# A change to a kernel

A Trainium2 kernel in raw Bass. Each change is traced through the code before it is run; then its result is given, and at the end why.

## The inputs

From the reference program:

~~~python
D_MODEL = 1024
BATCH = 1
SEQ = 256
DEPTH = 1
DEC_BATCH = 1
DEC_SEQ = 1024
PAST_LEN = 128
D_A = 1024
A_CHUNK = 128
A_GROUPS = 8
A_GROUP_DIM = D_A // A_GROUPS
D_B = 1024
B_HEAD_DIM = 128
B_HEADS = D_B // B_HEAD_DIM
B_CHUNK = 16
N_EXPERTS = 16
EXPERT_FF = 1024
CAPACITY_FACTOR = 2
EPS = 1e-6
SPLIT_SIZES = (D_A, D_A, D_B, D_B, D_B, D_B, D_B, D_MODEL, D_MODEL)
D_IN = 2 * D_A + 5 * D_B + 2 * D_MODEL
kernel_name = "hybrid_gmlp_hgrn2_ec_encoder"
_drawn_inputs = setup_inputs
def setup_inputs(seed: int = 0) -> dict:
    key = jax.random.key(seed)
    ks = jax.random.split(key, 20)
    f32 = jnp.float32
    def nrm(k, shape, scale):
        return jax.random.normal(k, shape, f32) * scale
    return {
        'x_prompt': nrm(ks[0], (BATCH, SEQ, D_MODEL), 1.0),
        'x_sample': nrm(ks[1], (DEC_BATCH, DEC_SEQ, D_MODEL), 1.0),
        'norm1_g': 1.0 + nrm(ks[2], (DEPTH, D_MODEL), 0.02),
        'w_in': nrm(ks[3], (DEPTH, D_MODEL, D_IN), D_MODEL ** -0.5),
        'a_vnorm_g': 1.0 + nrm(ks[4], (DEPTH, D_A), 0.02),
        'a_spatial_w': nrm(ks[5], (DEPTH, A_GROUPS, A_CHUNK, A_CHUNK), A_CHUNK ** -0.5),
        'a_spatial_b': 1.0 + nrm(ks[6], (DEPTH, A_GROUPS, A_CHUNK), 0.02),
        'b_lb_logits': 1.0 + nrm(ks[7], (2, DEPTH, D_B), 0.1),
        'b_onorm_g': 1.0 + nrm(ks[8], (DEPTH, B_HEAD_DIM), 0.02),
        'w_branch_a': nrm(ks[9], (DEPTH, D_A, D_MODEL), D_A ** -0.5),
        'w_branch_b': nrm(ks[10], (DEPTH, D_B, D_MODEL), D_B ** -0.5),
        'w_out': nrm(ks[11], (DEPTH, D_MODEL, D_MODEL), D_MODEL ** -0.5),
        'norm2_g': 1.0 + nrm(ks[12], (DEPTH, D_MODEL), 0.02),
        'w_router': nrm(ks[13], (DEPTH, D_MODEL, N_EXPERTS), D_MODEL ** -0.5),
        'w_exp_gate': nrm(ks[14], (DEPTH, N_EXPERTS, D_MODEL, EXPERT_FF), D_MODEL ** -0.5),
        'w_exp_up': nrm(ks[15], (DEPTH, N_EXPERTS, D_MODEL, EXPERT_FF), D_MODEL ** -0.5),
        'w_exp_down': nrm(ks[16], (DEPTH, N_EXPERTS, EXPERT_FF, D_MODEL), EXPERT_FF ** -0.5),
        'final_g': 1.0 + nrm(ks[17], (D_MODEL,), 0.02),
    }
def setup_inputs(seed=0):
    import zlib
    import numpy as np
    out = dict(_drawn_inputs(seed))
    spreads = {}
    factors = {'a_vnorm_g': 5.754,
     'a_spatial_b': 5.931,
     'b_onorm_g': 4.906,
     'norm2_g': 3.549,
     'final_g': 2.871}
    for name, (base, spread) in spreads.items():
        noise = np.random.default_rng([zlib.crc32(name.encode()), seed]).standard_normal(out[name].shape)
        drawn = base * np.exp(spread * noise) if base else spread * noise
        out[name] = __import__('jax').numpy.asarray(drawn.astype(out[name].dtype))
    for name, factor in factors.items():
        out[name] = (out[name] * factor).astype(out[name].dtype)
    return out
~~~

## The kernel

This version passes the check below. Parts that the changes do not touch are left out, as marked.

~~~python
from contextlib import ExitStack
import concourse.bass as bass
from concourse import mybir
F32 = mybir.dt.float32
F32R = mybir.dt.float32r
U32 = mybir.dt.uint32
I32 = mybir.dt.int32
U8 = mybir.dt.uint8
ALU = mybir.AluOpType
ACT = mybir.ActivationFunctionType
AX = mybir.AxisListType
P = 128
D = 1024
# ... lines 14 to 16 left out
T = T_PROMPT + T_SAMPLE
# ... lines 18 to 20 left out
HEADS = D // P
# ... lines 22 to 26 left out
PART = 320
PARTS = T // PART
LEVELS = 7
CREDIT = 8
COL_U, COL_V, COL_Q, COL_I, COL_ZF, COL_ZB, COL_GO, COL_GA, COL_GB = (j * D for j in range(9))
# ... lines 32 to 59 left out
class WeightStream:
# ... lines 61 to 82 left out
    def split_hi(self, nc, act, r, t):
        rs, s = self.raw_slot[t], self.slot[t]
        n = self.per * r + t - self.back(self.slot, t)
        turn = self.raw_slot.count(rs) * r + self.raw_slot[:t + 1].count(rs)
        act.wait_ge(self.group_done, PARTS * (n + 1 + CREDIT))
        act.wait_ge(self.loaded[rs], 16 * turn)
        nc.scalar.activation(self.hi[s][:], self.raw[rs][:], ACT.Copy).then_inc(self.hi_ready, 1)
    def split_lo(self, nc, pool, r, t):
        rs, s = self.raw_slot[t], self.slot[t]
        pool.wait_ge(self.hi_ready, self.per * r + t + 1 + CREDIT)
        nc.gpsimd.tensor_tensor(self.lo[s][:], self.raw[rs][:], self.hi[s][:].bitcast(F32),
                                ALU.subtract).then_inc(self.lo_ready, 1)
    def multiply(self, nc, pe, r, t, part, x_hi, x_lo):
        g = PARTS * t + part
# ... lines 97 to 99 left out
        pe.wait_ge(self.bank_free[b], PARTS // 2 * self.per * r + g // 2 + CREDIT)
# ... lines 101 to 106 left out
    def result(self, eng, r, t, part):
        g = PARTS * t + part
        eng.wait_ge(self.group_done, PARTS * self.per * r + g + 1 + PARTS * CREDIT)
        return self.out[g % 2][:, 0:PART], self.bank_free[g % 2]
    def moved(self, eng, r, t):
        for b in range(2):
            eng.wait_ge(self.bank_free[b], PARTS // 2 * (self.per * r + t + 1) + CREDIT)
    def pe_credit(self, pe):
        pe.sem_inc(self.group_done, PARTS * CREDIT)
# ... lines 116 to 191 left out
def constants(nc, C, st, b_lb_logits, b_onorm_g, a_vnorm_g):
# ... lines 193 to 196 left out
    C.lb = st.sb("lb", [P, 2, HEADS])
    C.one_minus_lb = st.sb("one_minus_lb", [P, 2, HEADS])
    C.onorm = st.sb("onorm", [P, 1])
    C.vnorm = st.sb("vnorm", [P, GROUPS])
    with Stage(nc, "const") as s:
        logits = s.sb("logits", [P, 2, HEADS])
        top, expo, prob = (s.sb(n, [P, 2, HEADS]) for n in ("top", "expo", "prob"))
# ... lines 204 to 265 left out
def hgrn2(nc, C, w_in, h_hi, h_lo, yb_dram):
    order = (COL_I, COL_Q, COL_ZF, COL_ZB, COL_GO)
    TI, TQ, TZF, TZB, TGO = range(5)
    with Stage(nc, "hg") as st:
        W = WeightStream(st, len(order))
# ... lines 271 to 302 left out
        after = {j: [j] for j in range(STEPS)}
        def sp_round(sp, r):
            for t, c in enumerate(order):
# ... lines 306 to 325 left out
        def act_move(act, r, t, part):
# ... lines 327 to 330 left out
            elif t == TQ:
                nc.scalar.activation(q[:, c], out, ACT.Copy).then_inc(free, 1)
            elif t in (TZF, TZB):
# ... lines 334 to 339 left out
        def dve_project(dve, r):
            every = [x[:].rearrange("p (n two) -> p n two", two=2) for x in (K_odd, K_even, K_rest)]
            odd, even, rest = every
            for z, (f, k, t) in enumerate(((f_f, odd, TZF), (f_b, even, TZB))):
                lb, om = C.lb[:, z, bass.ds(r, 1)], C.one_minus_lb[:, z, bass.ds(r, 1)]
                for b in range(2):
                    dve.wait_ge(W.bank_free[b], PARTS // 2 * (W.per * r + t + 1) + CREDIT)
# ... lines 347 to 354 left out
        def pe_values(pe, r):
            for b in range(2):
                pe.wait_ge(W.bank_free[b], PARTS // 2 * (W.per * r + TI + 1) + CREDIT)
# ... lines 358 to 363 left out
            act.wait_ge(s["gla_step"], STEPS * (r - 1) + OUT + 1 + 2 * STEPS)
            nc.scalar.activation(v[:].rearrange("p (c t) -> p c t", t=P), Gc[:, 0:NT, :], ACT.Copy).then_inc(s["v_ready"], 1)
        def gla_at(g, step):
            return STEPS * g + step + 1 + 2 * STEPS
        def pe_step(pe, g, j):
            base = 3 * (j % 2)
            if j == DIAG:
                pe.wait_ge(s["v_ready"], g + 1)
                pe.wait_ge(s["k_sum_ready"], g + 1)
                for c in range(NT):
                    t = slice(c * P, (c + 1) * P)
                    mm = nc.tensor.matmul(bank_cols(0, c), k_sum[:, t], q[:, t], start=True, stop=True)
            elif j <= LEVELS:
                pe.wait_ge(s["Q_ready"], NQ * g + 2 * j + 2 * NQ)
                if j == 1:
                    pe.wait_ge(s["rt_ready"], g + CREDIT)
                    pe.wait_ge(s["gates_ready"], 6 * (g + 1))
                else:
                    pe.wait_ge(s["K_ready"], LEVELS * g + j - 1 + 2 * LEVELS)
                    pe.wait_ge(s["A_merged"], 8 * g + j - 1)
                b = 1 << (j - 1)
                for c in range(NT):
                    mm = nc.tensor.matmul(bank_cols(base, c), K_at(j)[:, c * P:(c + 1) * P], crossed(Q, T, c * P, P, b),
                                          start=True, stop=True)
            elif j in (KTF, KTB):
                pe.wait_ge(s["A_merged"], 8 * g + j - 1)
                pe.wait_ge(s["K_ready"], LEVELS * g + LEVELS + 2 * LEVELS)
                k = (K_f, K_b)[j == KTB]
                for c in range(NT):
                    mm = nc.tensor.transpose(bank_cols(base, c), k[:, c * P:(c + 1) * P], C.ident[:])
            elif j == STATE:
                pe.wait_ge(s["Kt_ready"], 2 * g + 2)
                for n, (Kt, c) in enumerate([(Kt_f, c) for c in state_f] + [(Kt_b, c) for c in state_b]):
                    t = slice(c * P, (c + 1) * P)
                    mm = nc.tensor.matmul(Gc[:, n, :], Kt[:, t], v[:, t], start=True, stop=True)
            elif j == OUT:
                pe.wait_ge(s["S_ready"], 16 * (g + 1))
                pe.wait_ge(s["A_merged"], 8 * g + 8)
                pe.wait_ge(s["Q_ready"], NQ * g + NQ + 2 * NQ)
                for c in range(NT):
                    t = slice(c * P, (c + 1) * P)
                    terms = [(v[:, t], A[:, t])]
                    if c not in firsts_f:
                        terms.append((S_f[:, c, :], Q_f[:, t]))
                    if c not in firsts_b:
                        terms.append((S_b[:, c, :], Q_b[:, t]))
                    for n, (lhs, rhs) in enumerate(terms):
                        mm = nc.tensor.matmul(bank_cols(0, c), lhs, rhs, start=(n == 0), stop=(n == len(terms) - 1))
            else:
                pe.wait_ge(s["sq_ready"], g + 1)
                for a in range(0, T, 512):
                    z = min(a + 512, T)
                    mm = nc.tensor.matmul(G[:, 3 + a // 512, :, :].rearrange("p c t -> p (c t)")[:, 0:z - a],
                                          C.ones[:], sq[:, a:z], start=True, stop=True)
            mm.then_inc(s["gla_step"], 1)
        def pe_round(pe, r, g, project, gla):
            for t in range(len(order)):
                for part in range(PARTS):
                    if project:
                        W.multiply(nc, pe, r, t, part, h_hi, h_lo)
                    n = PARTS * t + part
                    if gla and n in after:
                        for j in after[n]:
                            pe_step(pe, g, j)
            if project:
                pe_values(pe, r)
        def act_gla(act, g, j):
            if j in (KTF, KTB):
                act.wait_ge(s["gla_step"], gla_at(g, j))
                Kt = (Kt_f, Kt_b)[j == KTB]
                base = 12 * (j % 2)
                if j == KTB:
                    act.wait_ge(s["y_stored"], 16 * (g + CREDIT))
                nc.scalar.activation(Kt[:].rearrange("p (c t) -> p c t", t=P), Gc[:, base:base + NT, :],
                                     ACT.Copy).then_inc(s["Kt_ready"], 1)
            elif j == OUT:
                act.wait_ge(s["gla_step"], gla_at(g, OUT))
                nc.scalar.activation(sq[:].rearrange("p (c t) -> p c t", t=P), Gc[:, 0:NT, :],
                                     ACT.Square).then_inc(s["sq_ready"], 1)
            elif j == ONES:
# ... lines 444 to 456 stand in the diff
                        act_move(act, r, t, part)
                    if gla:
                        for j in after.get(PARTS * t + part, ()):
# ... lines 460 to 474 stand in the diff
                    pool_level(pool, g, j)
        def pool_level(pool, g, j):
            pool.wait_ge(s["K_copied"], LEVELS * g + j)
            if j >= 2:
                pool.wait_ge(s["K_ready"], LEVELS * g + j - 1 + 2 * LEVELS)
            else:
                pool.wait_ge(s["k_sum_ready"], g + 1)
            pool.wait_ge(s["tot_ready"], 2 * (LEVELS * g + j))
            (old, n), (new, _), (rest, _) = quarters(K_at(j), j), quarters(K_at(j + 1), j), quarters(K_rest, j)
            for i in range(n):
                F, tot = ((f_f, tot_f), (f_b, tot_b))[i % 2]
                total = total_of(F, tot, j - 1).rearrange("p (m n) -> p m n", n=n)[:, :, i ^ 1]
                dst = new if i in (0, 3) else rest
                op = nc.gpsimd.tensor_tensor(dst[:, :, i, :], old[:, :, i, :], over(total, 1 << (j - 1)), ALU.mult)
            op.then_inc(s["K_ready"], 1)
        def dve_copy(dve, g, j):
            if j >= 2:
                dve.wait_ge(s["gla_step"], gla_at(g, j - 1))
                dve.wait_ge(s["K_ready"], LEVELS * g + j - 1 + 2 * LEVELS)
                st.stand(dve)
            (new, n), (rest, _) = quarters(K_at(j + 1), j), quarters(K_rest, j)
            c = slice(1, 3) if n == 4 else slice(1, 2)
            nc.vector.tensor_copy(new[:, :, c, :], rest[:, :, c, :]).then_inc(s["K_copied"], 1)
        tot_at = [0]
        for l in range(1, LEVELS + 1):
            tot_at.append(tot_at[-1] + (T >> l))
        def total_of(F, tot, l):
            return F[:] if l == 0 else tot[:, tot_at[l - 1]:tot_at[l]]
        def level_total(F, tot, j):
            return total_of(F, tot, j - 1).rearrange("p (n two) -> p n two", two=2)
        def dve_start(dve, g):
            dve.wait_ge(s["gates_ready"], 6 * (g + 1))
            for b in range(2):
                dve.wait_ge(W.bank_free[b], PARTS // 2 * (W.per * g + TQ + 1) + CREDIT)
            dve.wait_ge(s["gla_step"], gla_at(g - 1, OUT))
            dve.wait_ge(s["rt_ready"], g + CREDIT)
            nc.vector.tensor_tensor(Q_f[:], q[:], f_f[:], ALU.mult).then_inc(s["Q_ready"], 1)
            dve.wait_ge(s["silu_ready"], g + 1)
            nc.vector.tensor_tensor(Q_b[:], q[:], f_b[:], ALU.mult).then_inc(s["Q_ready"], 1)
            for l in range(1, LEVELS + 1):
                if l >= 2:
                    dve.wait_ge(s["tot_ready"], 2 * (LEVELS * g + l - 1))
                for F, tot in ((f_f, tot_f), (f_b, tot_b)):
                    two = level_total(F, tot, l)
                    nc.vector.tensor_tensor(total_of(F, tot, l), two[:, :, 0], two[:, :, 1], ALU.mult).then_inc(s["tot_ready"], 1)
        def dve_merge(dve, g, j):
            if j == DIAG:
                dve.wait_ge(s["A_clear"], 1)
            else:
                dve.wait_ge(s["A_merged"], 8 * g + j)
            dve.wait_ge(s["gla_step"], gla_at(g, j))
            st.stand(dve)
            for out, c0, c1 in spans(3 * (j % 2)):
                n = c1 - c0
                cp = nc.vector.copy_predicated(A[:, c0 * P:c1 * P].rearrange("p (c t) -> p c t", t=P),
                                               C.mask[:, j, :].unsqueeze(1).broadcast_to([P, n, P]), out)
            cp.then_inc(s["A_merged"], 1)
        def dve_level(dve, g, j):
            b = 1 << (j - 1)
            dve.wait_ge(s["gla_step"], gla_at(g, j))
            dve.wait_ge(s["Q_ready"], NQ * g + 2 * j + 2 * NQ)
            for Q, F, tot, side in ((Q_f, f_f, tot_f, 1), (Q_b, f_b, tot_b, 0)):
                total = level_total(F, tot, j)
                half = pairs(Q[:], b)[:, :, side, :]
                nc.vector.tensor_tensor(half, half, over(total[:, :, 1 - side], b), ALU.mult).then_inc(s["Q_ready"], 1)
        def dve_states(dve, g):
            dve.wait_ge(s["gla_step"], gla_at(g, STATE))
            totf, totb = total_of(f_f, tot_f, LEVELS), total_of(f_b, tot_b, LEVELS)
            runs = [(n, c, c + 1, S_f, totf, c in firsts_f) for n, c in enumerate(state_f)]
            runs += [(n + len(state_f), c, c - 1, S_b, totb, c in firsts_b) for n, c in enumerate(state_b)]
            half = len(state_f)
            for i in range(half):
                for n, c, to, S, tot, first in (runs[i], runs[i + half]):
                    done = 2 * i + (S is S_b)
                    if not first:
                        dve.wait_ge(s["S_ready"], 16 * g + done - 1)
                    if first:
                        nc.vector.tensor_copy(S[:, to, :], Gc[:, n, :]).then_inc(s["S_ready"], 1)
                    else:
                        nc.vector.scalar_tensor_tensor(out=S[:, to, :], in0=S[:, c, :], scalar=tot[:, c:c + 1],
                                                       in1=Gc[:, n, :], op0=ALU.mult, op1=ALU.add).then_inc(s["S_ready"], 1)
        def dve_output(dve, g):
            dve.wait_ge(s["silu_ready"], g + 1)
            nc.vector.tensor_scalar(y[:], so[:], C.onorm[:], None, ALU.mult).then_inc(s["so_used"], 1)
            dve.wait_ge(s["rt_ready"], g + 1 + CREDIT)
            nc.vector.reciprocal(rt[:], rt[:]).then_inc(s["y_ready"], 1)
            dve.wait_ge(s["y_ready"], NY * g + 1 + CREDIT)
            dve.wait_ge(s["so_used"], g + 1 + CREDIT)
            nc.vector.tensor_tensor(y[:], y[:], rt[:], ALU.mult).then_inc(s["y_ready"], 1)
            dve.wait_ge(s["y_ready"], NY * g + 2 + CREDIT)
            y3 = y[:].rearrange("p (c t) -> p c t", t=P)
            nc.vector.tensor_tensor(y3, Gc[:, 0:NT, :], y3, ALU.mult).then_inc(s["y_ready"], 1)
        def dve_round(dve, r, g, project, gla):
            if gla:
                dve_start(dve, g)
                for j in range(LEVELS + 1):
                    if j:
                        dve_level(dve, g, j)
                    if j < LEVELS:
                        dve_copy(dve, g, j + 1)
                    dve_merge(dve, g, j)
                dve_states(dve, g)
                dve_output(dve, g)
            if project:
                dve_project(dve, r)
                dve_output_gate(dve, r)
        with st.block() as block:
            @block.sync
            def _(sp):
                sp.sem_inc(s["y_stored"], 16 * CREDIT)
                sp_round(sp, 0)
                with sp.Fori(0, HEADS - 1) as g:
                    sp_round(sp, g + 1)
                    store(sp, g)
                store(sp, HEADS - 1)
                sp.wait_ge(s["y_stored"], 16 * (HEADS + CREDIT))
            @block.scalar
# ... lines 592 to 610 stand in the diff
                pe.sem_inc(s["gla_step"], 2 * STEPS)
                pe.sem_inc(s["v_step"], CREDIT)
                pe_round(pe, 0, None, True, False)
                with pe.Fori(0, HEADS - 1) as g:
                    pe_round(pe, g + 1, g, True, True)
                pe_round(pe, None, HEADS - 1, False, True)
            @block.vector
            def _(dve):
                dve.sem_inc(s["Q_ready"], 2 * NQ)
                dve.sem_inc(s["y_ready"], CREDIT)
                dve.sem_inc(s["so_used"], CREDIT)
                dve_round(dve, 0, None, True, False)
                with dve.Fori(0, HEADS - 1) as g:
                    dve_round(dve, g + 1, g, True, True)
                dve_round(dve, None, HEADS - 1, False, True)
def chunks(ap):
    return ap.rearrange("p (c t) -> p c t", t=P)
def gmlp(nc, C, w_in, w_s, b_s, h_hi, h_lo, ya_dram):
    PER, ROUNDS = 2, GROUPS // 2
    with Stage(nc, "gm") as st:
        W = WeightStream(st, PER)
        v = st.sb("v", [P, GROUPS, T])
        act_out = [st.sb(f"act_out{t}", [P, T]) for t in range(PER)]
        vn = [st.sb(f"vn{t}", [P, T]) for t in range(PER)]
        ya = [st.sb(f"ya{t}", [P, T]) for t in range(PER)]
        sq = ya
        ws = [st.sb(f"ws{t}", [P, P]) for t in range(PER)]
        wsT = [st.sb(f"wsT{t}", [P, P]) for t in range(PER)]
        bias = [st.sb(f"bias{t}", [P, P]) for t in range(PER)]
        ssq = st.sb("ssq", [P, GROUPS, NT])
        var, std, rstd = (st.sb(n, [P, NT]) for n in ("var", "std", "rstd"))
        G = st.ps("G", [P, 6, 4, P])
        Gc = G[:].rearrange("p b c t -> p (b c) t")
        s = {n: st.sem(n) for n in ("v_turned", "v_copied", "v_squared", "v_summed", "var_ready", "std_ready",
                                    "rstd_ready", "vn_ready", "ws_turned", "wsT_ready", "mixed", "mix_scaled",
                                    "ya_ready")}
        ws_loaded = [st.sem(f"ws_loaded{t}") for t in range(PER)]
        bias_loaded = [st.sem(f"bias_loaded{t}") for t in range(PER)]
        ya_stored = [st.sem(f"ya_stored{t}") for t in range(PER)]
        def bank_set(t):
            return Gc[:, 12 * t:12 * t + NT, :], Gc[:, 12 * t + NT, :]
        def pe_turn_v(pe, r, t):
            n = PER * r + t
            W.moved(pe, r, t)
            pe.wait_ge(s["v_copied"], n - 1 + CREDIT)
            out, _ = bank_set(t)
            for c in range(NT):
                mm = nc.tensor.transpose(out[:, c, :], act_out[t][:, c * P:(c + 1) * P], C.ident[:])
            mm.then_inc(s["v_turned"], 1)
        def pe_v_round(pe, r, first):
            for t in range(PER):
                for part in range(PARTS):
                    W.multiply(nc, pe, r, t, part, h_hi, h_lo)
                    if part == 1 and not (first and t == 0):
                        pe_turn_v(pe, *((r, 0) if t == 1 else (r - 1, 1)))
        def act_move(act, r, t):
            for part in range(PARTS):
                out, free = W.result(act, r, t, part)
                nc.scalar.activation(act_out[t][:, part * PART:(part + 1) * PART], out,
                                     ACT.Gelu_apprx_tanh).then_inc(free, 1)
        def act_v_round(act, r):
            for t in range(PER):
                W.split_hi(nc, act, r + t, (t + 1) % PER)
                act.wait_ge(s["v_turned"], PER * r + t - 1 + CREDIT)
                act_move(act, r, t)
        def dve_v_round(dve, r):
            for t in range(PER):
                n = PER * r + t
                dve.wait_ge(s["v_turned"], n + 1 + CREDIT)
                out, _ = bank_set(t)
                nc.vector.tensor_copy(chunks(v[:, bass.ds(n, 1), :].rearrange("p a t -> p (a t)")), out).then_inc(s["v_copied"], 1)
                dve.wait_ge(s["v_squared"], n + 1)
                nc.vector.tensor_reduce(ssq[:, bass.ds(n, 1), :].rearrange("p a c -> p (a c)"), chunks(sq[t][:]),
                                        AX.X, ALU.add).then_inc(s["v_summed"], 1)
        def pool_v_round(pool, r):
            for t in range(PER):
                n = PER * r + t
                pool_split(pool, r + t, (t + 1) % PER)
                pool.wait_ge(s["v_copied"], n + 1 + CREDIT)
                pool.wait_ge(s["v_summed"], n - 1 + CREDIT)
                src = v[:, bass.ds(n, 1), :].rearrange("p a t -> p (a t)")
                nc.gpsimd.tensor_tensor(sq[t][:], src, src, ALU.mult).then_inc(s["v_squared"], 1)
        def pool_split(pool, r, t):
            W.split_lo(nc, pool, r, t)
# ... lines 695 to 710 left out
        def pe_u_round(pe, i):
            for t in range(PER):
                n = PER * i + t
                out, turned = bank_set(t)
                for part in range(PARTS):
# ... lines 716 to 727 left out
        def act_u_round(act, i, last):
            for t in range(PER):
                n = PER * i + t
                if not (last and t == PER - 1):
                    W.split_hi(nc, act, ROUNDS + i + t, (t + 1) % PER)
# ... lines 733 to 754 left out
        with st.block() as block:
            @block.sync
            def _(sp):
                for t in range(PER):
                    sp.sem_inc(ya_stored[t], 16 * CREDIT)
                with sp.Fori(0, ROUNDS) as r:
# ... lines 761 to 763 left out
                with sp.Fori(1, ROUNDS) as i:
# ... lines 765 to 770 left out
            def _(act):
                W.act_credit(act)
                act.sem_inc(s["wsT_ready"], CREDIT)
                W.split_hi(nc, act, 0, 0)
                with act.Fori(0, ROUNDS) as r:
# ... lines 776 to 778 left out
                with act.Fori(0, ROUNDS - 1) as i:
# ... lines 780 to 782 left out
            def _(pool):
                W.pool_credit(pool)
                W.split_lo(nc, pool, 0, 0)
                with pool.Fori(0, ROUNDS) as r:
                    pool_v_round(pool, r)
                with pool.Fori(0, ROUNDS - 1) as i:
# ... lines 789 to 792 left out
            def _(pe):
# ... lines 794 to 797 left out
                with pe.Fori(1, ROUNDS) as r:
                    pe_v_round(pe, r, False)
                pe_turn_v(pe, ROUNDS - 1, 1)
                with pe.Fori(0, ROUNDS) as i:
                    pe_u_round(pe, i)
            @block.vector
            def _(dve):
                for n in ("v_copied", "v_summed", "mix_scaled", "ya_ready"):
                    dve.sem_inc(s[n], CREDIT)
                with dve.Fori(0, ROUNDS) as r:
# ... lines 808 to 815 left out
                with dve.Fori(0, ROUNDS) as i:
# ... lines 817 to 835 left out
def merge(nc, name, w_in, col_gate, w_branch, y_dram, m_in, m_out, h_hi, h_lo):
    PER = 2
    GATE, BRANCH = 0, 1
    with Stage(nc, name) as st:
        W = WeightStream(st, PER)
# ... lines 841 to 850 left out
        def sp_tail(sp, r):
            if adds:
                sp.wait_ge(s["added"], PARTS * (r + 1) + PARTS * CREDIT)
# ... lines 854 to 856 left out
        def sp_prev(sp, r):
            if adds:
                sp.wait_ge(s["added"], PARTS * (r + CREDIT))
                st.stand(sp)
                sp.dma_start(m_prev[:], m_in[bass.ds(r * P, P), :]).then_inc(s["m_prev_loaded"], 16)
        def act_round(act, r, last):
            W.split_hi(nc, act, r, BRANCH)
            W.moved(act, r - 1, BRANCH)
            for part in range(PARTS):
                out, free = W.result(act, r, GATE, part)
                nc.scalar.activation(sg[:, part * PART:(part + 1) * PART], out, ACT.Sigmoid).then_inc(free, 1)
            if not last:
                W.split_hi(nc, act, r + 1, GATE)
        def dve_round(dve, r):
# ... lines 871 to 874 left out
            for part in range(PARTS):
# ... lines 876 to 878 left out
                if adds:
                    W_done = PARTS // 2 * (PER * r + BRANCH) + part // 2 + 1 + CREDIT
                    dve.wait_ge(W.bank_free[(PARTS * BRANCH + part) % 2], W_done)
                    nc.vector.tensor_tensor(m[:, c], m[:, c], m_prev[:, c], ALU.add).then_inc(s["added"], 1)
        with st.block() as block:
            @block.sync
            def _(sp):
# ... lines 886 to 891 left out
                with sp.Fori(1, KC) as r:
# ... lines 893 to 898 left out
            def _(act):
                W.act_credit(act)
                W.split_hi(nc, act, 0, GATE)
                split_rows(nc, st, act=act, S=S)
                with act.Fori(0, KC - 1) as r:
                    act_round(act, r, False)
                act_round(act, KC - 1, True)
            @block.gpsimd
            def _(pool):
                W.pool_credit(pool)
                W.split_lo(nc, pool, 0, GATE)
                split_rows(nc, st, pool=pool, S=S)
                W.split_lo(nc, pool, 0, BRANCH)
                with pool.Fori(1, KC) as r:
                    W.split_lo(nc, pool, r, GATE)
                    W.split_lo(nc, pool, r, BRANCH)
            @block.tensor
            def _(pe):
                W.pe_credit(pe)
                def pe_round(r):
                    for part in range(PARTS):
# ... lines 920 to 922 left out
                    for part in range(PARTS):
                        W.multiply(nc, pe, r, BRANCH, part, y_hi, y_lo)
                with pe.Fori(0, KC) as r:
                    pe_round(r)
            @block.vector
            def _(dve):
                dve.sem_inc(s["added"], PARTS * CREDIT)
# ... lines 930 to 932 left out
                with dve.Fori(0, KC) as r:
                    dve_round(dve, r)
def residual(nc, C, x_prompt, x_sample, w_out, m_dram, x2):
    PER, ROUNDS = 2, KC // 2
    with Stage(nc, "wo") as st:
        W = WeightStream(st, PER)
# ... lines 939 to 952 left out
        def pe_round(pe, r, first):
            for t in range(PER):
                for part in range(PARTS):
# ... lines 956 to 958 left out
        def act_round(act, r, last):
            for t in range(PER):
                if not (last and t == PER - 1):
                    W.split_hi(nc, act, r + t, (t + 1) % PER)
                act.wait_ge(s["turned"], PER * r + t - 1 + CREDIT)
                for part in range(PARTS):
                    out, free = W.result(act, r, t, part)
                    nc.scalar.activation(o[t][:, part * PART:(part + 1) * PART], out, ACT.Copy).then_inc(free, 1)
        with st.block() as block:
            @block.sync
            def _(sp):
# ... lines 970 to 974 left out
                with sp.Fori(1, ROUNDS) as r:
# ... lines 976 to 978 left out
            def _(act):
                W.act_credit(act)
                W.split_hi(nc, act, 0, 0)
# ... lines 982 to 984 left out
                with act.Fori(0, ROUNDS - 1) as r:
                    act_round(act, r, False)
                act_round(act, ROUNDS - 1, True)
            @block.gpsimd
            def _(pool):
                W.pool_credit(pool)
                W.split_lo(nc, pool, 0, 0)
                split_rows(nc, st, pool=pool, S=S)
                W.split_lo(nc, pool, 0, 1)
                with pool.Fori(1, ROUNDS) as r:
                    for t in range(PER):
                        W.split_lo(nc, pool, r, t)
            @block.tensor
            def _(pe):
# ... lines 999 to 1003 left out
                with pe.Fori(1, ROUNDS) as r:
# ... lines 1005 to 1007 left out
            def _(dve):
# ... lines 1009 to 1011 left out
                with dve.Fori(0, ROUNDS) as r:
# ... lines 1013 to 1017 left out
def route(nc, C, norm2_g, w_router, x2, x3, h2, aff):
    with Stage(nc, "rt") as st:
# ... lines 1020 to 1034 left out
        with st.block() as block:
            @block.sync
            def _(sp):
# ... lines 1038 to 1046 left out
                with sp.Fori(0, NT // 2 - 1) as i:
# ... lines 1048 to 1055 left out
            def _(act):
                act.sem_inc(s["hT_ready"], CREDIT)
                act.sem_inc(s["ssq_ready"], CREDIT)
                with act.Fori(0, NT // 2) as i:
# ... lines 1060 to 1079 left out
            def _(pe):
                pe.sem_inc(s["logits_ready"], CREDIT)
                with pe.Fori(0, NT // 2) as i:
# ... lines 1083 to 1102 left out
            def _(dve):
# ... lines 1104 to 1106 left out
                with dve.Fori(0, NT // 2) as i:
# ... lines 1108 to 1131 left out
def experts(nc, C, aff, h2, x3, w_g, w_u, w_d):
# ... lines 1133 to 1154 left out
    with Stage(nc, "ex") as st:
# ... lines 1156 to 1193 left out
        def split_hi(act, e, t):
            p, c = piece_of(t)
            act.wait_ge(loaded[p % RAW], 16 * (2 * e + p // RAW + 1))
            act.wait_ge(s["tile_done"], TILES * e + t - RING + 1 + CR)
            nc.scalar.activation(w_hi[t % RING][:], raw[p % RAW][:, :, c:c + P], ACT.Copy).then_inc(s["w_hi_ready"], 1)
        def split_lo(eng, ops, e, t):
            p, c = piece_of(t)
            eng.wait_ge(s["w_hi_ready"], TILES * e + t + 1)
            ops.tensor_tensor(w_lo[t % RING][:], raw[p % RAW][:, :, c:c + P], w_hi[t % RING][:].bitcast(F32),
                              ALU.subtract).then_inc(lo_done(e, t)[0], 1)
# ... lines 1204 to 1230 left out
        def act_expert(act, e, first, last):
            for t in range(TILES):
                if t == FIRST_DOWN - 1:
                    act_sigmoid(act, e, KC - 1)
                if t + AHEAD < TILES:
                    split_hi(act, e, t + AHEAD)
                elif not last:
                    split_hi(act, e + 1, t + AHEAD - TILES)
# ... lines 1239 to 1276 left out
        def dve_expert(dve, e, first, last):
            for t in range(TILES):
                n = t + DVE_AHEAD
                if n % 2 == 0 and not (last and n >= TILES):
                    split_lo(dve, nc.vector, e + n // TILES, n % TILES)
# ... lines 1282 to 1310 left out
        def pool_expert(pool, e, first, last):
            for t in range(TILES):
                n = t + AHEAD
                if n % 2 and not (last and n >= TILES):
                    split_lo(pool, nc.gpsimd, e + n // TILES, n % TILES)
# ... lines 1316 to 1372 left out
        with st.block() as block:
            @block.sync
            def _(sp):
# ... lines 1376 to 1379 left out
                with sp.Fori(1, NE) as e:
# ... lines 1381 to 1385 left out
            def _(act):
                act.sem_inc(s["y_moved"], CR)
                for t in range(AHEAD):
                    split_hi(act, 0, t)
                act_x(act, 0)
                act_expert(act, 0, True, False)
                with act.Fori(1, NE - 1) as e:
# ... lines 1393 to 1395 left out
            def _(pool):
                nc.gpsimd.tensor_copy(work_s[:], aff[:, T_PROMPT:]).then_inc(s["work_ready"], 1)
                nc.gpsimd.tensor_copy(work_p[:], aff[:, 0:T_PROMPT]).then_inc(s["work_ready"], 1)
                for t in range(1, AHEAD, 2):
                    split_lo(pool, nc.gpsimd, 0, t)
# ... lines 1401 to 1403 left out
                with pool.Fori(1, NE - 1) as e:
# ... lines 1405 to 1408 left out
            def _(pe):
# ... lines 1410 to 1415 left out
                with pe.Fori(1, NE - 1) as e:
# ... lines 1417 to 1419 left out
            def _(dve):
# ... lines 1421 to 1430 left out
                for t in range(0, DVE_AHEAD, 2):
                    split_lo(dve, nc.vector, 0, t)
                dve_x(dve, 0)
                dve_expert(dve, 0, True, False)
                with dve.Fori(1, NE - 1) as e:
# ... lines 1436 to 1524 left out
~~~

## The check

Each version is built for the chip and then run in the instruction-level simulator with its race detector on. The run must end, and the outputs must be finite and agree with the reference within bounds. A version can fail by a data race, a semaphore race, a deadlock, NaN or inf, wrong values, a read of memory that it has not written, or a refusal by the build. The simulator fills memory that was never written with NaN and refuses most reads of bytes that still belong to an earlier tile.

## Change 1, to the kernel above

~~~diff
--- before.py
+++ after.py
@@ -444,13 +444,13 @@
                 act.wait_ge(s["gla_step"], gla_at(g, ONES))
                 nc.scalar.activation(rt[:].rearrange("p (c t) -> p c t", t=P), Gc[:, 12:12 + NT, :], ACT.Sqrt,
                                      bias=C.eps[:], scale=1.0 / P).then_inc(s["rt_ready"], 1)
-        def act_round(act, r, g, project, gla):
-            if project:
-                W.split_hi(nc, act, r, 0)
+        def act_round(act, r, g, project, gla, more):
             for t in range(len(order)):
                 if project:
                     if t + 1 < len(order):
                         W.split_hi(nc, act, r, t + 1)
+                    elif more:
+                        W.split_hi(nc, act, r + 1, 0)
                     act_buffers(act, r, t)
                 for part in range(PARTS):
                     if project:
@@ -460,15 +460,17 @@
                             act_gla(act, g, j)
             if project:
                 act_values(act, r)
-        def pool_round(pool, r, g, project, gla):
+        def pool_round(pool, r, g, project, gla, more):
             levels = list(range(1, LEVELS + 1))
             if gla:
                 pool.wait_ge(s["gates_ready"], 6 * (g + 1))
                 pool.wait_ge(s["gla_step"], gla_at(g - 1, STATE))
                 nc.gpsimd.tensor_tensor(k_sum[:], K_odd[:], K_rest[:], ALU.add).then_inc(s["k_sum_ready"], 1)
             for t in range(len(order)):
-                if project:
-                    W.split_lo(nc, pool, r, t)
+                if project and t + 1 < len(order):
+                    W.split_lo(nc, pool, r, t + 1)
+                elif more:
+                    W.split_lo(nc, pool, r + 1, 0)
                 if not gla:
                     continue
                 for j in levels[2 * t:2 * t + 2]:
@@ -592,19 +594,23 @@
             def _(act):
                 W.act_credit(act)
                 act.sem_inc(s["rt_ready"], CREDIT)
-                act_round(act, 0, None, True, False)
-                with act.Fori(0, HEADS - 1) as g:
-                    act_round(act, g + 1, g, True, True)
-                act_round(act, None, HEADS - 1, False, True)
+                W.split_hi(nc, act, 0, 0)
+                act_round(act, 0, None, True, False, True)
+                with act.Fori(0, HEADS - 2) as g:
+                    act_round(act, g + 1, g, True, True, True)
+                act_round(act, HEADS - 1, HEADS - 2, True, True, False)
+                act_round(act, None, HEADS - 1, False, True, False)
             @block.gpsimd
             def _(pool):
                 W.pool_credit(pool)
                 pool.sem_inc(s["K_ready"], 2 * LEVELS)
                 nc.gpsimd.memset(A[:], 0.0).then_inc(s["A_clear"], 1)
-                pool_round(pool, 0, None, True, False)
-                with pool.Fori(0, HEADS - 1) as g:
-                    pool_round(pool, g + 1, g, True, True)
-                pool_round(pool, None, HEADS - 1, False, True)
+                W.split_lo(nc, pool, 0, 0)
+                pool_round(pool, 0, None, True, False, True)
+                with pool.Fori(0, HEADS - 2) as g:
+                    pool_round(pool, g + 1, g, True, True, True)
+                pool_round(pool, HEADS - 1, HEADS - 2, True, True, False)
+                pool_round(pool, None, HEADS - 1, False, True, False)
             @block.tensor
             def _(pe):
                 W.pe_credit(pe)
~~~

### Trace

1. The hunks in order.
 - `act_round`: drops `W.split_hi(nc, act, r, 0)` at the round's head, adds the parameter `more`, and in the last trip (t = 4) adds `W.split_hi(nc, act, r + 1, 0)` before that tile's moves. It touches `raw`, `hi`, `loaded`, `group_done`, `hi_ready`.
 - `pool_round`: in trip t the split becomes tile t + 1 instead of tile t, still ahead of the levels of that trip. At t = 4 it is `(r + 1, 0)` if `more`. It touches `raw`, `hi`, `lo`, `hi_ready`, `lo_ready`, and shifts `K_ready` relative to them.
 - Scalar block: a prologue `split_hi(0, 0)`, loop to `HEADS - 2`, one peeled round.
 - Pool block: a prologue `split_lo(0, 0)`, the same peeling.

2. Is the sequence of splits still each tile once, in order? HEADS = 1024/128 = 8. ScalarE: (0,0); round 0 gives (0,1)..(0,4),(1,0); the loop g = 0..5 handles r = 1..6 and ends with (7,0); the peeled r = 7, g = 6 gives (7,1)..(7,4) and nothing at t = 4, since `more` is False. The last call has `project` False and `more` False, so none. That is 40 splits. Pool: the same list; in the last call `project and ...` is False, and `elif more` is False. The counts `per * r + t + 1 + CREDIT` for `hi_ready` therefore keep their meaning. This closes.

3. Does the early load of (r+1, 0) close a cycle through the sync queue? The sync block runs `sp_round(sp, g + 1)` then `store(sp, g)`, so tile (g+2, 0) is loaded after the store of g. ScalarE now wants it at t = 4 of round g+1. `after = {j: [j] for j in range(STEPS)}` puts step j after group j. The steps are DIAG 0, levels 1 to 7, two transposes, STATE, OUT and ONES, so ONES appears to be step 12, after group 12, in tile 3. `dve_output(g)` needs `rt_ready`, which ScalarE raises at that point, before t = 4. No cycle shows from the printed lines. The waits in `sp_round` and `store` are left out.

4. Does `split_hi(r+1, 0)` wait on tile (r, 4), whose results ScalarE has not moved? It waits for `PARTS * (n + 1 + CREDIT)` with `n = per*(r+1) - back(slot, 0)`. If slot 0 was last used by tile 4, then back = 1 and the wait could not be met. The lists `slot` and `back` are left out, so this stays undecided and the verdict does not lean on it.

5. Pool's levels against its splits. T = 256 + 1024 = 1280, PART = 320, PARTS = 4. `levels[2*t:2*t+2]` gives t = 0: 1, 2; t = 1: 3, 4; t = 2: 5, 6; t = 3: 7. New Pool order in a round with `gla`:
 - t = 0: split (r,1), levels 1, 2.
 - t = 1: split (r,2), levels 3, 4.
 - t = 2: split (r,3), levels 5, 6.
 - t = 3: split (r,4), level 7.
 Before the change, the split at t = 2 was (r,2).
 The GpSimd stream is one in-order queue, and a blocked `pool.wait_ge` holds what follows it.

6. When is `hi_ready` raised for each tile? ScalarE issues `split_hi(r, t+1)` at the head of trip t, after all four parts of trip t-1 have been moved. Each move uses `out` and `free` from `W.result`, whose wait is `PARTS * self.per * r + g + 1 + PARTS * CREDIT` on `group_done`. So the hi of tile t+1 needs group 4t-1 finished on the PE, whatever the slots are. (Line 327 is left out, but the printed branches consume `out` and `free`, and reading a group requires it to have been multiplied.)

7. First gla round, r = 1, g = 0. On the PE, `pe_round` runs group n, then step n.
 - Pool t = 0 waits for hi of (1,1): ScalarE issues this at t = 0. No group of this round is needed by program order.
 - Pool t = 1 waits for hi of (1,2): ScalarE must have moved group 3. Group 3 follows step 2, which waits for `K_ready >= 7*0 + 1 + 14 = 15`. The credit is 14 and level 1 makes 15. Level 1 was issued in Pool's t = 0, so this is met.
 - Pool t = 2 waits for hi of (1,3): `hi_ready >= 5 + 3 + 1 + 8 = 17`. ScalarE must have moved group 7. Group 7 follows step 6 in PE program order.

8. Step 6 is within `j <= LEVELS`, so the PE executes `pe.wait_ge(s["K_ready"], LEVELS * g + j - 1 + 2 * LEVELS)` = 0 + 5 + 14 = 19. `K_ready` stands at 14 after the credit. `op.then_inc(s["K_ready"], 1)` is on the last multiply of each level only, so after levels 1 to 4 it is 18. Value 19 comes from level 5 alone, and level 5 stands behind the split of (1,3) in Pool's stream.

9. Could anything else break the ring?
 - Another `K_ready` source: the printed increments are `pool_level` and the credit `2 * LEVELS`; DVE raises `K_copied`, a different semaphore.
 - ScalarE running ahead: at n = 7 it must read group 7's PSUM result before the head of trip 2, where `split_hi(r, 3)` is called.
 - PE running ahead: `W.multiply` for group 7 is after `pe_step(pe, g, 6)`, since n = 6 is in `after`.
 - Extra `hi_ready` from elsewhere: by step 2 each tile contributes one. After the split of (1,2) the value is CREDIT + 8 = 16, against the 17 wanted, taking the left-out `act_credit` as the CREDIT that the waits assume.
 The ring is: Pool waits for hi(1,3); ScalarE waits for group 7; PE waits for `K_ready` 19; level 5 waits behind Pool's own wait.

10. The same test on the old order, to check the arithmetic. At t = 2 Pool wanted hi(1,2), needing group 3 and level 1. At t = 3 it wanted hi(1,3), needing group 7 and level 5, already issued at t = 2. At t = 4 it wanted hi(1,4), needing group 11; the steps up to 10 need level 7 at most, issued at t = 3. The old order has no ring, so the one-tile shift creates it.

11. Remaining places. The A `memset` and `A_clear` stay first in the Pool stream, and no new buffer or operand type appears. Round 0 has no gla, so Pool takes the `continue` and the splits pass. In the peeled r = 7 the same ring would stand.

12. Ranking. The ring of steps 7 to 9 is met on every schedule in the middle of round r = 1, since it consists of program order on three engines and counts with single producers. The possible self-wait of `split_hi(r+1, 0)` in step 4 would also be a hang. No race is needed to reach either. The forecast is a run that stops with Pool, ScalarE and TensorE waiting on each other.

Verdict before the run: it deadlocks (chance of passing: 3 in 100).

### Result

The version deadlocked.

~~~text
DeadlockException: Deadlock detected!
simulate(): machine quiescent with 7 timeline(s) still parked — deadlock:
  Core 0: PL waits for ACT, ACT waits for PE, PE waits for PL.
  The program has branches, so an instruction said to be still to come may never run.
  Core 0: PL is stuck at I-2960 (TensorTensor, kernel.py:93): hg_w_hi_ready (Sem165) is 16 and must be >= 17. ACT I-2566 (Activation, kernel.py:89) adds 1 on each pass of its loop, and ACT is stuck in that loop at I-2626; 8 more instructions would add to it.
  Core 0: ACT is stuck at I-2626 (Activation, kernel.py:332): hg_proj_group_done (Sem167) is 59 and must be >= 60. PE I-3683 (Matmult, kernel.py:105) adds 1 on each pass of its loop, and PE is stuck in that loop at I-3963; 19 more instructions would add to it.
  Core 0: PE is stuck at I-3963 (RegisterAlu, just before kernel.py:386): hg_K_ready (Sem173) is 18 and must be >= 19. PL I-2913 (TensorTensor, kernel.py:490) adds 1 on each pass of its loop, and PL is stuck in that loop at I-2960; 20 more instructions would add to it.
  Core 0: DVE is stuck at I-4843 (EventSemaphore, just before kernel.py:499): hg_K_ready (Sem173) is 18 and must be >= 19. PL I-2913 (TensorTensor, kernel.py:490) adds 1 on each pass of its loop, and PL is stuck in that loop at I-2960; 20 more instructions would add to it.
  Core 0: SP is stuck at I-2443 (EventSemaphore, just before kernel.py:310): hg_y_ready (Sem184) is 8 and must be >= 11. DVE I-4951 (Reciprocal, kernel.py:562) would add 1, but comes 59 instructions after I-4843, where DVE is stuck; 5 more instructions woul
~~~

## Trying a fix

Steps 7 to 9 hold: Pool's `hg_w_hi_ready` 16 of 17, ScalarE's `hg_proj_group_done` 59 of 60 and TensorE's `hg_K_ready` 18 of 19 are that ring. Level 5 must precede split (1,3) on Pool, so each trip's levels go before its advanced split; the prefetch stays.

~~~diff
--- before.py
+++ after.py
@@ -468,12 +468,11 @@
                 nc.gpsimd.tensor_tensor(k_sum[:], K_odd[:], K_rest[:], ALU.add).then_inc(s["k_sum_ready"], 1)
             for t in range(len(order)):
+                if gla:
+                    for j in levels[2 * t:2 * t + 2]:
+                        pool_level(pool, g, j)
                 if project and t + 1 < len(order):
                     W.split_lo(nc, pool, r, t + 1)
                 elif more:
                     W.split_lo(nc, pool, r + 1, 0)
-                if not gla:
-                    continue
-                for j in levels[2 * t:2 * t + 2]:
-                    pool_level(pool, g, j)
         def pool_level(pool, g, j):
             pool.wait_ge(s["K_copied"], LEVELS * g + j)
~~~

Levels 5 and 6 now precede the split of (r, 3), so `K_ready` reaches 19 and group 7 can run. Pool's order is the passing version's, except that split (r, 0) precedes `k_sum`; all 40 splits remain. The reported `hi_ready` of 16 includes (1, 0), so its slot wait was met. The remaining risk is that tile (r+1, 0) and its products now start before `act_values(r)`, where left-out waits might have relied on the old order. A pass is likely. Chance of passing: 86 in 100.

The patched version passed the check.

The run confirms that the version ends and passes; the patched version was not run on a chip. The patch cures the fault: every level again stands before the split whose hi needs it. What it gives up is most of Pool's shift: against the levels, the splits are back in the passing version's order, and only the split of (r + 1, 0) against `k_sum` stays early. ScalarE's early split is kept. The printed lines show no other place to mend.

## Why change 1 failed

The rule comes from the code: an engine's instructions run in stream order, so nothing behind a blocked wait may be what the wait's producer needs, followed through the other engines. Before the change, each trip's levels stood ahead of the split of tile t + 1, so the levels that a later hi depended on were already issued. A chip would likely hang too (not run). The Trainium skill's page on debugging hangs lists unsatisfiable semaphore waits as a cause.

The trace in hindsight. The forecast was right. Steps 7 to 9 decided it, resting on steps 5 and 6.

Step 3 rested partly on the left-out `sp_round` and `store`; SP is stuck on `hg_y_ready`, downstream of DVE, and the patched version settles that no sync-queue cycle stops the run.

Step 4 left open whether `split_hi(r + 1, 0)` waits on tile 4's own groups, since `slot` and `back` are left out. The patched version keeps that call and completes, so that second hang does not exist there. Step 9 took the left-out `act_credit` as 8, which the printed 16 bears out.

To carry over. When a wait is moved earlier in an in-order engine stream, list what now stands behind it and check whether the producer of that wait, followed through the other engines, needs one of those instructions. Do this at each trip, since here the first two were satisfied and the third closed the ring.
